# Two-layer mixer network with routed mixture-of-experts blocks, weights streamed through slots

A Trainium2 kernel in Tile, and a series of changes to it. Each change is traced through the code, then its result is given.

The kernel runs two layers, each a group of sequence mixers, an output projection and a block of 16 routed experts; layer 0 covers 512 columns and layer 1 only 256. Weights stream from DRAM in tiles of 8 KiB per partition through the 22 `slab` slots, which they share with activations, and `issue` keeps `live[0]` unfinished weight tiles requested ahead. In `moe`, tokens are gathered into rounds of 128 slots by one-hot matmuls in layer 1 and in layer 0's first round, or by indirect DMA in layer 0's later rounds, then pass through `gate_up`, `turned` and `down`, and are scattered back into `X`. TensorE does the matmuls and transposes into PSUM tags of one to three banks, while ScalarE and VectorE evacuate them and, with GPSIMD, combine. Data dependencies, `tc.issue_after` edges, and slots handed out in the order of first writes in the code give the order.

## The inputs

The reference program's inputs, by name, type and shape:

~~~text
x: float32 [1, 256, 1024]
c: float32 [1, 1024]
ctx: float32 [1, 256, 1024]
c_ctx: float32 [1024]
ada_w: float32 [2, 1024, 6144]
ada_b: float32 [2, 6144]
norm_mix: float32 [2, 1024]
norm_ffn: float32 [2, 1024]
w_in: float32 [2, 1024, 3584]
hgrn_lb_logits: float32 [2, 2, 256]
hgrn_norm: float32 [2, 256]
conv_w: float32 [2, 3, 256]
ret_decay_logit: float32 [2, 2, 4]
ret_norm: float32 [2, 256]
q_norm: float32 [2, 64]
k_norm: float32 [2, 64]
w_out: float32 [2, 1024, 1024]
router_group_w: float32 [2, 1024, 4]
router_group_b: float32 [2, 4]
router_expert_w: float32 [2, 1024, 16]
router_expert_b: float32 [2, 16]
expert_w_gate: float32 [2, 16, 1024, 512]
expert_w_up: float32 [2, 16, 1024, 512]
expert_w_down: float32 [2, 16, 512, 1024]
~~~

## The kernel

This version passes the check below. Parts that the changes do not touch are left out, as marked.

~~~python
from contextlib import ExitStack, nullcontext
from itertools import islice
import numpy as np
import concourse.bass as bass
import concourse.tile as tile
from concourse import mybir
from concourse.bass import ds
F32 = mybir.dt.float32
F32R = mybir.dt.float32r
BF16 = mybir.dt.bfloat16
I32 = mybir.dt.int32
U8 = mybir.dt.uint8
AF = mybir.ActivationFunctionType
OP = mybir.AluOpType
AX = mybir.AxisListType
D = 1024
NX = 256
NT = 512
DEPTH = 2
KT = D // 128
NE = 16
DE = 512
EPS = 1e-6
BLOCKS = ((2, 3, 3, 2), (2, 2, 2, 2))
EARLY = 2
SCJ = [6, 4]
KUV = [[[1, 1]], [[0, 1], [2, 1], [4, 1], [6, 1], [1, 1], [5, 1]]]
TGS = (("a",), ("a", "pj"))
MOVES = [[25, 1], [30, -2], [29, 3], [42, 2]]
AHO = [[0, 1, 2], [-1, 0, 1, 2]]
AHEAD = [[0, 1, 2, 3, 4, 5, 6, 7, 8, 9, 10, 11, 12], [8, 9, 10, 11, 12]]
PRE = [[[], []], [[1], []]]
PST = [[[8], [12]], [[8], []]]
TG = (("a",), ("pj",), ("m", "m"), "m")
MW = [[1, 1, 2, 1, 1, 2, 2, 1, 1, 2], [3, 2, 2, 1, 1, 1, 2, 1, 1, 2]]
FILL = [[0, 1, 2], 0]
NSLAB = 22
ADAP = [0, 4, 0, 0, 3, 2, 4, 3, 0, 0, 0, 0, 0, 0]
AS = 5
SJ = 4
SF = ('pf', 1, 7)
NTT = 6
LIVE = [[5, 6, 4, 7, 14, 14, 15, 11, 8], [5, 5, 8, 11, 15, 18, 12]]
SPLIT = [['VG', 'VV', 'VG', 'VG', 'VG', 'VG', 'VG', 'VG', 'VV', 'VG', 'VG', 'VG', 'VG', 'VG'], ['VG', 'VG', 'VG', 'VG', 'VG', 'VG', 'VG', 'VG', 'VG', 'VG', 'VG', 'VG', 'VG', 'GV']]
V_ADAB, V_NMIX, V_NFFN, V_LB, V_HN, V_RN, V_CONV = 0, 48, 56, 64, 72, 74, 76
V_ROUT, V_QN, V_KN, V_DEC, V_RB = 82, 338, 402, 466, 474
V_END = 494
C_ID, C_SEL1, C_MEAN, C_LATE = 0, 128, 132, 164
C_BONE, C_COS, C_SIN, C_SEL20, C_PAR, C_SLOT = 164, 292, 356, 420, 440, 446
C_TOK, C_EXP, C_LOW, C_TRI, C_LEV = 542, 550, 570, 586, 714
C_END = 842
def host_consts():
    p = np.arange(128)
    c = np.zeros((128, C_END), np.float32)
    c[:, C_ID:C_ID + 128] = np.eye(128)
    c[:, C_BONE:C_BONE + 128] = (p[:, None] // 64 == p[None, :] // 64) / 64.0
    c[:, C_SEL1] = p % 32 == 0
    inv = (10000.0 ** (-np.arange(16, dtype=np.float32) / np.float32(16))).astype(np.float32)
    for ch in range(2):
        t = np.arange(128) + ch * 128
        row, col = (t // 64).astype(np.float32), (t % 64).astype(np.float32)
        ang = np.concatenate([row[:, None] * inv, col[:, None] * inv], -1).astype(np.float32)
        c[:, C_COS + 32 * ch:C_COS + 32 * ch + 32] = np.cos(ang)
        c[:, C_SIN + 32 * ch:C_SIN + 32 * ch + 32] = np.sin(ang)
# ... lines 65 to 82 left out
def build(tc, xT, cT, vec, cst, ada, w_in, w_out, wg, wu, wd, outT, es, dbg=None):
    nc = tc.nc
    dbg = dbg or {}
    V, S, G, T = nc.vector, nc.scalar, nc.gpsimd, nc.tensor
    con = es.enter_context(tc.tile_pool(name="con", bufs=1))
    slab = es.enter_context(tc.tile_pool(name="slab", bufs=NSLAB))
    wk = es.enter_context(tc.tile_pool(name="wk", bufs=2))
    psp = es.enter_context(tc.tile_pool(name="ps", bufs=4, space=bass.MemoryType.PSUM))
    drm = es.enter_context(tc.tile_pool(name="drm", bufs=1, space=bass.MemoryType.DRAM))
    cnt = [0]
    def nm(s):
        cnt[0] += 1
        return f"{s}_{cnt[0]}"
    def sl(shape, dt=F32, name="s"):
        return slab.tile([128] + list(shape), dt, name=nm(name), tag="s")
    PSB = {"pj": 3, "h": 2, "m": 2, "a": 1}
    def ps(tag, shape=(512,), name="ps"):
        return psp.tile([128] + list(shape), F32, name=nm(name), tag=tag, bufs=PSB[tag])
    TB = {"t": NTT}
    def wt(shape, tag, dt=F32, bufs=None):
        if tag in TB:
            return wk.tile([128, 516], dt, name=nm(tag), tag=tag, bufs=TB[tag])[:, :shape[0]]
        return wk.tile([128] + list(shape), dt, name=nm(tag), tag=tag, **({"bufs": bufs} if bufs else {}))
    def tap(name, ap, idx=None):
        if name in dbg:
            nc.scalar.dma_start(dbg[name] if idx is None else dbg[name][idx], ap)
    def mm(out, lhsT, rhs, start, stop, **kw):
        return T.matmul(out, lhsT, rhs, start=start, stop=stop, **kw)
    def act(out, in_, f=AF.Copy, **kw):
        return S.activation(out, in_, f, **kw)
    def tt(out, a, b, op, eng=V):
        return eng.tensor_tensor(out, a, b, op=op)
    cs_raw = con.tile([128, KT, 2], F32, name="cs_raw")
    nc.scalar.dma_start(cs_raw, cT)
    cb = con.tile([128, C_LATE], F32, name="cb")
    vs = con.tile([128, DEPTH, V_ROUT], F32, name="vs")
    vb = con.tile([128, V_END - V_ROUT], F32, name="vb")
    mk = con.tile([128, 7, 128], U8, name="mk")
    def load_x():
        t = [sl([8, 256], name="X") for _ in range(2)]
        for s in range(2):
            nc.sync.dma_start(t[s], xT[s])
        return lambda j, s: t[s][:, j]
    X0 = load_x()
    va = con.tile([128, V_NFFN], F32, name="va")
    nc.scalar.dma_start(cb, cst[:, :C_LATE])
    nc.scalar.dma_start(va, vec[:, 0, :V_NFFN])
    ident = cb[:, C_ID:C_ID + 128]
    sel1 = cb[:, C_SEL1:C_SEL1 + 1]
    mean32 = cb[:, C_MEAN:C_MEAN + 32]
    cl = con.tile([128, C_TRI - C_LATE], F32, name="cl")
    par8 = con.tile([128, 2], F32, name="par8")
    def late(o, n):
        return cl[:, o - C_LATE:o - C_LATE + n]
    bone, par = late(C_BONE, 128), late(C_PAR, 2)
    epst = con.tile([128, 1], F32, name="epst")
    V.memset(epst, EPS)
    tri = con.tile([128, 128], BF16, name="tri")
    ones = con.tile([128, 128], BF16, name="ones")
    G.memset(ones, 1.0)
    onec = con.tile([128, 1], F32, name="onec")
    G.memset(onec, 1.0)
    csil = con.tile([128, KT, 2], F32, name="csil")
    csil0 = con.tile([128, 2, 32], F32, name="csil0")
    G.memset(csil0, 0.0)
    sg0 = con.tile([128, KT, 2], F32, name="sg0")
# ... lines 149 to 151 left out
    tokid = con.tile([128, 4, 2], BF16, name="tokid")
    iotok = con.tile([128, NT], F32, name="iotok")
    G.iota(iotok, pattern=[[1, NT]], base=0, channel_multiplier=0, allow_small_or_imprecise_dtypes=True)
    def layer_consts(l):
        nc.sync.dma_start(vb, vec[:, l, V_ROUT:])
# ... lines 157 to 171 left out
    def add(key, src):
        sources[key] = src
    def add_in(l, *gs):
        for g in gs:
            add(("in", l, g), w_in[l, g])
    def add_out(l):
        for g in range(4):
            add(("out", l, g), w_out[l, g])
    def add_ada(l, q, k0=0, k1=KT):
        for k in range(k0, k1):
            add(("ada", l, q, k), ada[l, q, k])
    def add_exp(l, blocks):
        for e0, together in ((e, t) for q in range(4) for t in (2 if blocks[q] == 2 else 1,) for e in range(4 * q, 4 * q + 4, t)):
            for i, (w, j) in enumerate(((wg, 8), (wu, 8), (wd, 4))):
                for h in range(2):
                    for e in range(e0, e0 + together):
                        r = w[l, e].rearrange("(p j) f -> p j f", j=j)
                        by_load = max(blocks) != min(blocks) and e >= EARLY
                        add(("exp", l, e, 2 * i + h), (w, l, e, h, j) if by_load else r[:, j // 2 * h:j // 2 * h + j // 2, :])
    def issue(n=0):
        while issued[0] < min(max(n, ended[0] + live[0]), len(plan)):
            i = issued[0]
            src = plan[i]
            if isinstance(src, tuple):
                w, l, e, h, j = src
                if e not in loaded and e in ids_at:
                    loaded[e] = nc.values_load(ids_at[e], engines=[mybir.EngineType.SP], min_val=0, max_val=NE - 1)
                if e not in loaded:
# ... lines 200 to 205 left out
    def keep(n):
        live[0] = n
        issue()
    def take(*key):
        i = where[key]
        issue(i + 1)
        return tiles.pop(i)
    def done(n=1):
        ended[0] += n
        issue()
    mods = [con.tile([128, 48, 2], F32, name=f"mods{l}") for l in range(DEPTH)]
# ... lines 217 to 237 left out
    def ada_quad(l, q, after={}):
        pm = ps("a", name="ada")
        for k in range(KT):
            w = take('ada', l, q, k)
            M = 32 if k == 0 else 2
# ... lines 243 to 259 left out
    def gains(l, scale_kind, vofs, j0=0, j1=8, a=None):
        if a is None:
            a = con.tile([128, 8, 2], F32, name=nm("gain"))
        n = j1 - j0
        V.scalar_tensor_tensor(a[:, j0:j1], mods[l][:, 8 * scale_kind + j0:8 * scale_kind + j1, :], 1.0,
                               (vs[:, l] if l or vofs != V_NMIX else va)[:, vofs + j0:vofs + j1][:, :, None].to_broadcast([128, n, 2]),
                               op0=OP.add, op1=OP.mult)
        return a
    class Rms:
        def __init__(self, X, ns, added=True):
            self.X, self.ns, self.added = X, ns, added
            if added:
                self.sq = [[wt([256], f"rstd{s}", bufs=1)] for s in range(ns)]
            else:
                self.sums = [ps("m", name="ss") for _ in range(ns)]
        def row(self, j):
            g = j % 4
            for s in range(self.ns):
# ... lines 278 to 288 left out
        def again(self, s):
            acc, last = self.sq[s]
            act(acc, self.X(0, s), AF.Square)
            for j in range(1, 7):
                act(last, self.X(j, s), AF.Square)
                tt(acc, acc, last, OP.add, G)
            act(last, self.X(7, s), AF.Square)
        def end(self, wide=True):
            n = 2 * self.ns
            pc = ps("m", [n], name="ssb")
# ... lines 299 to 325 left out
    def modulated(X, rs, gain, shift, j, out):
        for s, r in enumerate(rs):
            xn = wt([256], "t")
            tt(xn, X(j, s), r, OP.mult)
            o = out[:, s * NX:(s + 1) * NX]
            if s:
                V.tensor_scalar(o, xn, gain[:, j, s:s + 1], shift[:, j, s:s + 1], op0=OP.mult, op1=OP.add)
            else:
                act(o, xn, AF.Identity, bias=shift[:, j, s:s + 1], scale=gain[:, j, s:s + 1])
    def pair(tiles_):
        per = 8 // len(tiles_)
        return lambda j: tiles_[j // per][:, j % per]
    def eight(n, dt, name):
        per = 2048 // n if n > NX else 8
        return [sl([per, n], dt, name) for _ in range(8 // per)]
    ahead, spread, ready = {}, {}, {}
    ENG = [[tuple(V if c == "V" else G for c in e) for e in es_] for es_ in SPLIT]
    def weave(*streams):
        live = [[g, k] for g, k in streams]
        while live:
            for item in list(live):
                for _ in range(item[1]):
                    if next(item[0], "end") == "end":
                        live.remove(item)
                        break
    def run(g):
        for _ in g:
            pass
    def chain(*streams):
        for g in streams:
            yield from g
    def split_w(w, engs):
        parts = []
        for k in (0, 4):
            eng = engs[k // 4]
            t = sl([2, 4, 256], F32R, "wsp")
            act(t[:, 0], w[:, k:k + 4])
            tt(t[:, 1], w[:, k:k + 4], t[:, 0].bitcast(F32), OP.subtract, eng)
            parts.append(t)
        del w
        done()
        return (lambda k: parts[k // 4][:, 0, k % 4]), (lambda k: parts[k // 4][:, 1, k % 4])
    def mixers(l, X, sums, first, fill, deep):
        full = l == 0
        NQ = NT if full else NX
        NCQ = NQ // 128
# ... lines 372 to 385 left out
        gain = con.tile([128, 8, 2], F32, name=nm("gain"))
        SB = {"mix": None}
        def mx(k):
            if SB["mix"] is None:
                SB["mix"] = pair(eight(NQ, F32, "mix"))
            return SB["mix"](k)
# ... lines 392 to 438 left out
        def feat(n=NQ):
            p = [ps("pj", name="pf") for _ in range(2)]
            return p, [(p[c][:, :n], 'f', c, n) for c in range(2)]
        def tok(c0=0, c1=4):
            p = [ps("pj", [2, 256], name="ptk") for _ in range((c1 - c0) // 2)]
            return p, [(p[(ch - c0) // 2][:, ch % 2], 't', ch, ch % 2) for ch in range(c0, c1)]
# ... lines 445 to 456 left out
        def rows(g, zs, k0, k1):
            (whi, wlo), p = zs[g]
            for k in range(k0, k1):
                for c in range(2):
                    cs = slice(128 * c, 128 * c + 128)
                    mm(p[c], whi(k)[:, cs], hxh(k), k == 0, False)
                    mm(p[c], whi(k)[:, cs], hxl(k), False, False)
                    last = mm(p[c], wlo(k)[:, cs], hxh(k), False, k == 7)
            return last
        def forget():
            Fg = SB["F"] = sl([4, 512], name="F")
            Kp = SB["K"] = sl([4, 512], name="K")
            if not full:
                lb = con.tile([128, 2, 4], F32, name="lb")
                dl = con.tile([128, 4], F32, name="dl")
# ... lines 472 to 498 left out
        def hgrn_qi():
# ... lines 500 to 503 left out
            else:
                QQ = sl([8, NQ], name="Q")
# ... lines 506 to 514 left out
            TV = SB["TV"] = sl([2048], name="TV")
# ... lines 516 to 519 left out
        def KU(l, hp, i):
            return V if [i, hp] in KUV[l] else G
        def hgrn():
# ... lines 523 to 526 left out
            else:
                AA = sl([4, NCQ, 256], name="A")
# ... lines 529 to 537 left out
            def a_diag(h, rows=slice(0, 128), t0=0, t1=128):
                base = Am[h // 2][rows, h % 2, 0, t0:t1]
                dims = [[512, NCQ // 2], [384, 2], [1, t1 - t0]]
                return bass.AP(tensor=base.tensor, offset=base.offset, ap=[list(base.ap[0])] + dims)
            def a_off(h):
                return Am[h // 2][:, h % 2].rearrange("p (a b) t -> p a (b t)", b=2)[:, :, 128:384]
            def upd(dst, Bt, hs, B, fwd_hi, n0, n1, eng):
                v = dst[:, hs, n0:n1].rearrange("p h (n two b) -> p h n two b", two=2, b=B)
                t = Bt[:, hs, n0 // B:n1 // B].rearrange("p h (n two) -> p h n two", two=2)
                for rows, hi in ((slice(0, 64), fwd_hi), (slice(64, 128), not fwd_hi)):
                    x = v[rows, :, :, 1 if hi else 0, :]
                    y = t[rows, :, :, 0 if hi else 1][:, :, :, None].to_broadcast([64, 2, (n1 - n0) // (2 * B), B])
                    tt(x, x, y, OP.mult, eng)
            def level(hp, i):
# ... lines 552 to 561 left out
                B = 1 << i
# ... lines 563 to 596 left out
        def head_norm(hp, p, gofs, kidx):
            sq = wt([512], "t")
            act(sq[:, :NQ], p, AF.Square)
            pm = ps("m", name="hn")
            mm(pm[:, :NQ], bone, sq[:, :NQ], True, True)
            rr = wt([512], "t")
            act(rr[:, :NQ], pm[:, :NQ], AF.Sqrt, bias=epst)
            V.reciprocal(rr[:, :NQ], rr[:, :NQ])
            V.scalar_tensor_tensor(mx(kidx), p, vs[:, l, gofs + hp:gofs + hp + 1], rr[:, :NQ], op0=OP.mult, op1=OP.mult)
# ... lines 606 to 633 left out
        def att_norm():
# ... lines 635 to 670 left out
            QZ = SB["QZ"] = sl([4, NQ], name="QZ")
# ... lines 672 to 682 left out
        def attention():
            ar, QZ, KT_ = SB["ar"], SB["QZ"], SB["an"][:, 1536:2048]
            for kv in range(2):
                if full:
                    PA = [sl([6, 256], name="PT") for _ in range(2)]
                else:
                    PP = sl([8, 256], name="PT")
                    PA = [PP[:, 0:4], PP[:, 4:8]]
# ... lines 691 to 717 left out
        def ret_qk():
            RQV = SB["RQV"] = sl([2048], name="RQV")
            RQ = SB["RQ"] = RQV[:, 0:2 * NQ].rearrange("p (c n) -> p c n", c=2)
            RK = SB["RK"] = sl([4, 512], name="RK")
# ... lines 722 to 731 left out
        def ret_v():
            Vr = SB["Vr"] = SB["RQV"][:, 1024:2048].rearrange("p (c e) -> p c e", c=4)
            pv, o = tok()
            yield from project(8, o)
            for ch in range(2):
                act(Vr[:, 2 * ch:2 * ch + 2], pv[ch])
            yield
        def conv():
            CB = sl([4, NQ], name="convb")
# ... lines 741 to 766 left out
        def gates():
            SG = SB["SG"] = sl([2, NQ], name="gate")
# ... lines 769 to 778 left out
        def decays():
            lgt = con.tile([128, 3, 8], F32, name=nm("lg"))
# ... lines 781 to 808 left out
        def retention():
            Dm, RQ, RK, Vr = SB["Dm"], SB["RQ"], SB["RK"], SB["Vr"]
            for hp in range(2):
                if full:
                    PR = [sl([4, NQ], name="pr") for _ in range(2)]
                else:
                    PP = sl([8, NQ], name="pr")
                    PR = [PP[:, 0:4], PP[:, 4:8]]
# ... lines 817 to 864 left out
        def split_mix(*ks):
            for k in ks:
                act(pair(mh)(k), mx(k))
                tt(pair(ml)(k), mx(k), pair(mh)(k).bitcast(F32), OP.subtract)
                yield
# ... lines 870 to 876 left out
    class Logits:
# ... lines 878 to 891 left out
        def rows(self):
            for j in range(8):
                g = j % 4
                for s in range(self.ns):
                    last = mm(self.p[32 * g:32 * g + 32, NX * s:NX * s + NX], self.w[s][:, j], self.X(j, s), j < 4 and s == 0,
                              j >= 4 and s == self.ns - 1, skip_group_check=True)
            return last
    class Tokens:
        def __init__(self, l, X, ns, gain):
            self.X, self.ns, self.gain, self.shift = X, ns, gain, mods[l][:, 24:32, :]
            self.t = [sl([2, 1024], name="hrow") for _ in range(ns)]
            self.rows = [t[:, c] for t in self.t for c in range(2)]
        def row(self, j):
            g = wt([512], "t")
            for s in range(self.ns):
                V.tensor_scalar(g[:, NX * s:NX * s + NX], self.X(j, s), self.gain[:, j, s:s + 1], None, op0=OP.mult)
            p = ps("m", name="tp")
            for c in range(2 * self.ns):
                T.transpose(p[:, 128 * c:128 * c + 128], g[:, 128 * c:128 * c + 128], ident)
            for s in range(self.ns):
                o = self.t[s].rearrange("p c (k f) -> p c f k", k=8)[:, :, 16 * j:16 * j + 16]
# ... lines 913 to 917 left out
        def shifts(self):
            self.wide = sl([self.ns, 1024], name="shift")
            for s in range(self.ns):
                for h in range(2):
                    p = ps("m", name="sh")
                    for j in range(4):
                        T.transpose(p[:, 128 * j:128 * j + 128], self.shift[:, 4 * h + j, s:s + 1].to_broadcast([128, 128]), ident)
                    act(self.wide[:, s].rearrange("p (k f) -> p k f", k=8)[:, :, 64 * h:64 * h + 64],
                        p.rearrange("p (f k) -> p k f", k=8))
        def end(self, c, r):
            return V.scalar_tensor_tensor(self.rows[c], self.rows[c], r[:, c:c + 1], self.wide[:, c // 2], op0=OP.mult, op1=OP.add)
    def out_proj(l, mh, ml, X, gate):
# ... lines 930 to 934 left out
        for g in range(4):
            pw = [ps("pj", name="pw") for _ in range(2)]
            hi, lo = ahead.pop(g) if g in ahead else split_w(take('out', l, g), (V, G))
            if g in AHO[l] and g < 3:
                ahead[g + 1] = split_w(take('out', l, g + 1), (V, G))
            for n_, k in enumerate(order):
# ... lines 941 to 946 left out
            for c in range(2):
                j = 2 * g + c
                for s in range(ns):
                    V.scalar_tensor_tensor(X(j, s), pw[c][:, NX * s:NX * s + NX], gate[:, j, s:s + 1], X(j, s),
                                           op0=OP.mult, op1=OP.add)
                sums.row(j)
                if g < 3:
                    sums.tokens.row(j)
            if g == 0:
                sums.tokens.shifts()
        with tc.issue_after(sums.logits.rows().ins):
            sums.tokens.row(6)
            sums.tokens.row(7)
        return sums
    keep_ = [con.tile([128, 4, 16], F32, name=k) for k in ("posm", "ovc")]
    mb_ = con.tile([128, 4, 16], BF16, name="mb")
    mw_ = con.tile([128, 4, 4, 16], BF16, name="mw")
    ys = drm.tile([2 * NT + 128, 1024], F32, name="ys")
    def moe(l, X, sums, gate, filler):
# ... lines 966 to 969 left out
        most = max(nbs)
        sorted_ = most != min(nbs)
        cap0 = 32 * nbs[0]
        rounds = [(q, i) for q in range(4) for i in range(nbs[q])]
        base = [sum(nbs[:q]) for q in range(4)]
# ... lines 975 to 978 left out
        for c in range(nch):
            mm(pl[:, c, 0:20], part[:, 128 * c:128 * c + 128], late(C_SEL20, 20), True, True)
        sums.end(False)
        direct = nch == 2
        hd = None if direct else drm.tile([n, 1024], F32, name=f"hd{l}")
        hrow = tokens.rows
        def rows_of(c):
            done_ = tokens.end(c, sums.rtok)
            if not direct:
                nc.scalar.dma_start(hd[128 * c:128 * c + 128, :], hrow[c])
            return done_
        rows_of(0)
        for _ in range(8):
            next(filler, None)
        NS = 5 * nch
# ... lines 994 to 996 left out
        def part_(i, o, *shape):
            v = rw[i][:, o:o + int(np.prod(shape))]
            names = "abcd"[:len(shape)]
            return v.rearrange(f"p ({' '.join(names)}) -> p {' '.join(names)}", **dict(zip(names, shape)))
# ... lines 1001 to 1019 left out
        V.tensor_reduce(rank, eq, axis=AX.X, op=OP.add)
        V.tensor_scalar(ohg, sets(rank)[:, :, 0], 0.0, None, op0=OP.is_equal)
        mb = mb_[:, :nch]
        og = ohg[:, :, :, None].to_broadcast([128, nch, 4, 4])
        mb4 = mb.rearrange("p c (g e) -> p c g e", g=4)
        V.scalar_tensor_tensor(mb4, sets(rank)[:, :, 1:5], 2.0, og, op0=OP.is_lt, op1=OP.mult)
        pc = ps("m", [32, 16], name="cum")
        for c in range(nch):
            for d in range(c + 1):
                mm(pc[:, c], tri if d == c else ones, mb[:, d], d == 0, d == c)
        V.scalar_tensor_tensor(posm, pc[:, 0:nch], 1.0, mb, op0=OP.add, op1=OP.mult)
        def slot_of(out, e0, ne, cap):
            return tt(out, late(C_SLOT, cap)[:, None, None, :].to_broadcast([128, nch, ne, cap]),
               posm[:, :, e0:e0 + ne][:, :, :, None].to_broadcast([128, nch, ne, cap]), OP.is_equal)
        row = sl([2, 1024], name="row")
        S32 = row[:, 0, 0:nch * 2 * cap0].rearrange("p (c e s) -> p c e s", c=nch, e=2)
        last = slot_of(S32, 0, 2, cap0)
        x = row[:, 1].rearrange("p (j s) -> p j s", j=8)
        pg = [ps("pj", [4, 128], name="gx") for _ in range(2)]
        for c in range(1, nch):
            with tc.issue_after(last.ins):
                spread["H"] = rows_of(c)
        if sorted_:
            nl = NE - EARLY
            key, load = part_(3, 0, NE), part_(3, NE, NE)
            oh, ids = part_(3, 2 * NE, nl, nl), part_(3, 2 * NE + nl * nl, nl)
            big = rw_[:, 0:2].rearrange("p a b -> p (a b)")[:, 0:nch * nl * nl].rearrange("p (c r e) -> p c r e", c=nch, r=nl)
            pt = ps("m", [NE], name="cum")
            for d in range(nch):
                mm(pt, ones, mb[:, d], d == 0, d == nch - 1)
            at = late(C_SLOT, 96)
            with tc.issue_after(spread["H"].ins):
                V.scalar_tensor_tensor(key, pt, float(NE), at[:, 0:NE], op0=OP.mult, op1=OP.subtract)
            tt(oh, key[:, EARLY:][:, None, :].to_broadcast([128, nl, nl]), key[:, EARLY:][:, :, None].to_broadcast([128, nl, nl]), OP.is_ge)
            G.memset(load[:, 0:EARLY], 0.0 if nbs[0] == most else float(NE))
# ... lines 1055 to 1065 left out
            idn = con.tile([128, nl], I32, name="idn")
# ... lines 1067 to 1069 left out
            issue()
        idxf, idxi, rowt, Xg, Pm, ws, outs, W = {}, {}, {}, {}, {}, {}, {}, {}
        def first_rows(c):
            hv = hrow[c].rearrange("p (j f) -> p j f", j=8)
            for j in range(8):
                last = mm(pg[j // 4][:, j % 4], hv[:, j], S32.rearrange("p c e s -> p c (e s)")[:, c, 0:128],
                          c == 0 and j % 4 == 0, c == nch - 1, skip_group_check=True)
            return last
        for c in range(nch):
            last = first_rows(c)
        with tc.issue_after(last.ins):
            for _ in filler:
                pass
        copied = V.tensor_copy(x[:, 0:4], pg[0])
        last = act(x[:, 4:8], pg[1])
        Xg[0] = x
        if direct:
            rowt[1] = sl([2, 1024], name="row")
        keep(LIVE[l][5])
        def by_load(v):
            tt(big, v[:, :, EARLY:][:, :, None, :].to_broadcast([128, nch, nl, nl]), oh[:, None].to_broadcast([128, nch, nl, nl]), OP.mult)
            V.tensor_reduce(v[:, :, EARLY:], big, axis=AX.X, op=OP.add)
        if sorted_:
            V.tensor_scalar(load, load, float(full_), float(32 * (most - min(nbs))), op0=OP.is_le, op1=OP.mult)
            V.tensor_scalar(load, load, float(32 * min(nbs)), None, op0=OP.add)
            tt(over, posm, load[:, None, :].to_broadcast([128, nch, NE]), OP.is_gt)
            with tc.issue_after(copied.ins):
                by_load(posm)
        else:
            V.tensor_scalar(over, posm, float(cap0), None, op0=OP.is_gt)
        def slots(q):
            nb = nbs[q]
            QS = 128 * nb
            Sq = wt([4 * 384], "S", BF16, bufs=1)[:, :nch * QS].rearrange("p (c s) -> p c s", c=nch)
            slot_of(Sq.rearrange("p c (e s) -> p c e s", e=4), 4 * q, 4, 32 * nb)
            p = ps("m", [256, 2], name="ix")
            for r_ in range(nb):
                for c in range(nch):
                    mm(p[:, r_], Sq[:, c, 128 * r_:128 * r_ + 128], tokid[:, c], c == 0, c == nch - 1)
            a = wt([nb, 2], f"ixa{nb}", bufs=2)
            V.tensor_copy(a, p[:, 0:nb])
            fx, ix = wt([nb], f"ixf{nb}", bufs=3), wt([nb], f"ixi{nb}", I32, bufs=3)
            V.scalar_tensor_tensor(fx, a[:, :, 0], 128.0, a[:, :, 1], op0=OP.mult, op1=OP.add)
            V.tensor_scalar(fx, fx, -128.0, None, op0=OP.add)
            V.tensor_scalar(ix, fx, 0.0, None, op0=OP.max)
            for r_ in range(nb):
                idxf[base[q] + r_] = fx[:, r_:r_ + 1]
                idxi[base[q] + r_] = ix[:, r_:r_ + 1]
            return Sq
        def gather(r):
            rowt[r] = sl([2, 1024], name="row")
            nc.gpsimd.indirect_dma_start(out=rowt[r][:, 0], out_offset=None, in_=hd[:, :],
                                         in_offset=bass.IndirectOffsetOnAxis(ap=idxi[r], axis=0))
        S0 = slots(0)
        if not direct:
            gather(1)
        V.tensor_reduce(top, lgx, axis=AX.X, op=OP.max)
        tt(lgx, lgx, top.to_broadcast([128, NS, 4]), OP.subtract)
        with tc.issue_after(last.ins):
            act(lgx, lgx, AF.Exp)
        V.tensor_copy(e_, sets(lgx)[:, :, 1:5])
# ... lines 1131 to 1143 left out
        NP = 3
        if not direct:
            NP = 4
# ... lines 1147 to 1152 left out
        V.tensor_copy(mw[:, :, 0], comb16)
        tt(rest16, comb16, mw[:, :, 0], OP.subtract)
        V.tensor_copy(mw[:, :, 1], rest16)
        tt(rest16, rest16, mw[:, :, 1], OP.subtract)
        V.tensor_copy(mw[:, :, 2], rest16)
        novr = wt([1], "novr")
        V.tensor_reduce(novr, over, axis=AX.XY, op=OP.add)
        pf = ps("m", name="nov")
        mm(pf[0:1, 0:1], novr, onec, True, True)
        flag = con.tile([1, 1], I32, name=nm("flag"))
        V.tensor_copy(flag, pf[0:1, 0:1])
        NR = len(rounds)
        by_dma, ysl, yrow, behind = 0 if direct else NR - 2, {}, [], [None]
        def weigh(q, Sq):
            nb = nbs[q]
            for r_ in range(nb):
                p = ps("m", [NP, 4], name="ww")
                for c in range(nch):
                    mm(p, Sq[:, c, 128 * r_:128 * r_ + 128], mw_[:, c, 0:NP, 4 * q:4 * q + 4], c == 0, c == nch - 1)
                w = wt([1], "wsl", bufs=6)
                jk = wt([4, 4], "wslj", bufs=2)
                eo = C_EXP + (0 if nb == 3 else 12) + 4 * r_
                tt(jk[:, 0:NP], p, late(eo, 4)[:, None, :].to_broadcast([128, NP, 4]), OP.mult)
                V.tensor_reduce(w, jk[:, 0:3], axis=AX.XY, op=OP.add)
                ws[base[q] + r_] = w
                if base[q] + r_ < by_dma:
                    fx = idxf[base[q] + r_]
                    y, yi = wt([3], "ysl", bufs=2), wt([1], "ysi", I32, bufs=6)
                    V.tensor_reduce(y[:, 0:1], jk[:, 3], axis=AX.X, op=OP.add)
                    V.tensor_scalar(y[:, 1:2], late(C_TOK + 1, 1), float(2 * NT + 256), None, op0=OP.add)
                    V.scalar_tensor_tensor(y[:, 1:2], fx, 0.0, y[:, 1:2], op0=OP.is_lt, op1=OP.mult)
                    V.scalar_tensor_tensor(y[:, 2:3], fx, 2.0, y[:, 0:1], op0=OP.mult, op1=OP.add)
                    tt(yi, y[:, 1:2], y[:, 2:3], OP.add)
                    ysl[base[q] + r_] = yi
        def fetch(r):
            q, i = rounds[r]
            if i == 0:
                weigh(q, slots(q) if q else S0)
            if r > 1 and not direct:
                gather(r)
            if r > 1 and r % 2 and direct:
                rowt[(r + 1) // 2] = sl([2, 1024], name="row")
        def mark(r):
            P = wt([NT], "t", F32R)[:, :n]
            V.tensor_scalar(P, iotok[:, :n], idxf[r], None, op0=OP.is_equal)
            Pm[r] = P
        def place(r):
            if direct:
                S = wt([nch * 128], "t").rearrange("p (c s) -> p c s", c=nch)
                slot_of(S.rearrange("p c (e s) -> p c e s", e=2), 2 * r, 2, cap0)
                x = rowt[(r + 1) // 2][:, r % 2].rearrange("p (j s) -> p j s", j=8)
            else:
                row = rowt.pop(r)
                x = row[:, 1].rearrange("p (j s) -> p j s", j=8)
                rv = row[:, 0].rearrange("p (j f) -> p j f", j=8)
            for hf in range(2):
                p = ps(TG[2][hf], [4, 128], name="gx")
                for j in range(4):
                    if direct:
                        for c in range(nch):
                            mm(p[:, j], hrow[c].rearrange("p (j f) -> p j f", j=8)[:, 4 * hf + j], S[:, c], c == 0, c == nch - 1)
                    else:
                        T.transpose(p[:, j], rv[:, 4 * hf + j], ident)
                if hf:
                    act(x[:, 4:8], p)
                else:
                    V.tensor_copy(x[:, 0:4], p)
            Xg[r] = x
            if r >= by_dma:
                mark(r)
        def experts(r):
            q, i = rounds[r]
            return [4 * q + (4 * i + b) // nbs[q] for b in range(4)]
        def columns(r):
            eb = experts(r)
            if eb[0] == eb[1] and eb[2] == eb[3]:
                return [(0, 64, eb[0]), (64, 64, eb[2])]
            return [(32 * b, 32, eb[b]) for b in range(4)]
        def finish(r, *pieces):
            for e in set(experts(r)):
                if r == NR - 1 or e not in experts(r + 1):
                    for i in pieces:
                        W[e][i] = None
                        done()
        def gate_up(r):
            eb = experts(r)
            for e in sorted(set(eb)):
                if e not in W:
                    W[e] = [take('exp', l, e, i) for i in range(6)]
            x = Xg.pop(r)
            pg, pu = ps("pj", name="g"), ps("pj", name="u")
            for pt, base in ((pg, 0), (pu, 2)):
# ... lines 1245 to 1254 left out
        def turned(hs):
            p = ps(TG[3], name="hT")
            for jj in range(4):
                behind[0] = T.transpose(p[:, 128 * jj:128 * jj + 128], hs.rearrange("p (f e) -> p f e", e=4)[:, :, jj], ident)
            hT = wt([512], "t").rearrange("p (a b) -> p a b", a=4)
            act(hT, p.rearrange("p (a b) -> p a b", a=4))
            return hT
        def down(r, hT):
# ... lines 1263 to 1270 left out
            finish(r, 5)
            w = ws.pop(r)
            if r < by_dma:
                if r % 2 == 0:
# ... lines 1275 to 1277 left out
                V.tensor_scalar(o[:, 512:1024], pd[1], w, None, op0=OP.mult)
                nc.gpsimd.indirect_dma_start(out=ys[:, :], out_offset=bass.IndirectOffsetOnAxis(ap=ysl.pop(r), axis=0),
                                             in_=o, in_offset=None)
                return
            ohl = sl([2, 1024], F32R, "o")
            for nn in range(2):
                fs = slice(512 * nn, 512 * nn + 512)
                act(ohl[:, 0, fs], pd[nn], AF.Copy, scale=w)
                V.scalar_tensor_tensor(ohl[:, 1, fs], pd[nn], w, ohl[:, 0, fs].bitcast(F32),
                                       op0=OP.mult, op1=OP.subtract)
            outs[r] = ohl
        def scatter(rlist, tags=None, sums=None):
            tags = tags or TGS[l]
            for j in range(8):
# ... lines 1292 to 1300 left out
                if sums:
                    sums.row(j)
                if j == 7:
                    for r in rlist:
                        outs.pop(r), Pm.pop(r)
                yield
        def collect(tags=None):
# ... lines 1308 to 1316 left out
            for j in range(8):
                p = ps(tags[j % len(tags)], name="sct")
                for c in range(nch):
                    with tc.issue_after(behind[0].ins):
                        T.transpose(p[:, 128 * c:128 * c + 128], yt[c][:, 0, 128 * j:128 * j + 128], ident)
                for s in range(ns):
                    V.scalar_tensor_tensor(X(j, s), p[:, NX * s:NX * s + NX], gate[:, j, s:s + 1], X(j, s),
# ... lines 1324 to 1326 left out
        fetch(1)
        if not by_dma:
            mark(0)
        pend, sc = [], iter(())
        for r in range(NR):
            if r >= NR - 2 and l + 1 < DEPTH:
                keep(LIVE[l][9 - NR + r])
            hs = gate_up(r)
            if r == 1:
                keep(LIVE[l][6])
            if r + 2 < NR:
                fetch(r + 2)
            if r + 1 < NR:
                place(r + 1)
            if by_dma:
                hs = turned(hs)
                if r == NR - 1:
                    run(sc)
            else:
# ... lines 1346 to 1349 left out
            if r < by_dma:
                if r == by_dma - 1:
                    sc = collect(TG[1] + TGS[l])
                    next(sc)
                continue
            pend.append(r)
            if len(pend) == 2 and r < NR - 1:
                run(sc)
                sc, pend = scatter(pend), []
        run(sc)
        sums = Rms(X, ns) if l + 1 < DEPTH else None
        if sums:
            ready[0] = split_w(take('in', l + 1, 0), ENG[l + 1][0])
        run(scatter(pend, TG[1], sums))
        rv = nc.values_load(flag[0:1, 0:1], min_val=0, max_val=2 * NT)
        with tc.If(rv > 0):
            hx = sl([2, 1024], name="fh")
            wb = [sl([2048], name="fw") for _ in range(2)]
            hs, hT, wc = wt([512], "t"), wt([512], "t"), wt([1], "novr")
            pa, pb, pd = ps("m", name="fa"), ps("m", name="fb"), [ps("h", name="fd") for _ in range(2)]
            with tc.For_i(0, NE, 1) as e:
                for c in range(nch):
                    if not direct:
                        nc.sync.dma_start(hx[:, 0], hd[128 * c:128 * c + 128, :])
                    hv = (hrow[c] if direct else hx[:, 0]).rearrange("p (j f) -> p j f", j=8)
                    for hf in range(2):
                        for j in range(4):
                            T.transpose(pd[hf][:, 128 * j:128 * j + 128], hv[:, 4 * hf + j], ident)
                        V.tensor_copy(hx[:, 1, 512 * hf:512 * hf + 512], pd[hf])
                    for w_, p in ((wg, pa), (wu, pb)):
                        src = w_[l, ds(e, 1)].rearrange("a (p j) f -> p (a j) f", j=8)
                        for hf in range(2):
                            w = wb[hf].rearrange("p (j f) -> p j f", j=4)
                            nc.sync.dma_start(w, src[:, 4 * hf:4 * hf + 4, :])
                            for j in range(4):
                                k = 4 * hf + j
                                mm(p, hx[:, 1, 128 * k:128 * k + 128], w[:, j], k == 0, k == 7)
                    act(hs, pa, AF.Silu)
                    tt(hs, hs, pb, OP.mult)
                    for jj in range(4):
                        T.transpose(pa[:, 128 * jj:128 * jj + 128], hs.rearrange("p (f e) -> p f e", e=4)[:, :, jj], ident)
                    V.tensor_copy(hT, pa)
                    src = wd[l, ds(e, 1)].rearrange("a (p j) d -> p (a j) d", j=4)
                    for hf in range(2):
                        w = wb[hf].rearrange("p (j d) -> p j d", j=2)
                        nc.sync.dma_start(w, src[:, 2 * hf:2 * hf + 2, :])
                        for j in range(2):
                            jj = 2 * hf + j
                            for nn in range(2):
                                mm(pd[nn], hT[:, 128 * jj:128 * jj + 128], w[:, j, 512 * nn:512 * nn + 512], jj == 0, jj == 3)
                    V.tensor_copy(wc, ovc[:, c, ds(e, 1)])
                    for nn in range(2):
                        V.tensor_scalar(hx[:, 0, 512 * nn:512 * nn + 512], pd[nn], wc, None, op0=OP.mult)
                    s = c // 2
                    for hf, p in ((0, pa), (1, pb)):
                        for j in range(4):
                            o = 512 * hf + 128 * j
                            T.transpose(p[:, 128 * j:128 * j + 128], hx[:, 0, o:o + 128], ident)
                            xs = X(4 * hf + j, s)[:, 128 * (c % 2):128 * (c % 2) + 128]
                            V.scalar_tensor_tensor(xs, p[:, 128 * j:128 * j + 128], gate[:, 4 * hf + j, s:s + 1], xs,
                                                   op0=OP.mult, op1=OP.add)
            if sums:
# ... lines 1412 to 1414 left out
    def nothing(*_):
        return iter(())
    consts = late_consts()
    def first0(half):
        if half == 0:
            ada_half(0)
        if half == 1:
            ada_half(1)
            next(consts)
        if half == 2:
            run(consts)
        return iter(())
    ada11 = ada_quad(1, 1, {0: SJ, 3: 'rs', AS: SF})
    def first1(half):
        if half < 0:
            layer_consts(1)
        return islice(ada11, AS) if half < 0 else iter(())
    def tap_x(name, X):
        for k in range(8):
            for s in range(2):
                tap(name, X(k, s), (slice(None), k, slice(NX * s, NX * s + NX)))
# ... lines 1436 to 1457 left out
    for i, d in MOVES:
        keys.insert(i + d, keys.pop(i))
    for key in keys:
        where[key] = len(plan)
        plan.append(sources[key])
    keep(LIVE[0][0])
    sums = Rms(X0, 2, False)
    for j in range(8):
        sums.row(j)
    mh, ml = mixers(0, X0, sums, first0, lambda i: (nothing(), ada_quad(0, 1), ada_quad(0, 2), nothing())[FILL[0][i]], LIVE[0])
    X = load_x()
    keep(LIVE[0][3])
    sums = out_proj(0, mh, ml, X, mods[0][:, 16:24, :])
    tap_x("x1", X)
    keep(LIVE[0][4])
    sums = moe(0, X, sums, mods[0][:, 40:48, :], ada_quad(1, 0))
    tap_x("x2", X)
    keep(LIVE[1][0])
    mh, ml = mixers(1, X, sums, first1, lambda i: chain(ada11, ada_quad(1, 2, {0: SF})) if i == FILL[1] else nothing(), LIVE[1])
    keep(LIVE[1][3])
    sums = out_proj(1, mh, ml, X, mods[1][:, 16:24, :])
    keep(LIVE[1][4])
    moe(1, X, sums, mods[1][:, 40:48, :], nothing())
    for j in range(8):
# ... lines 1482 to 1521 left out
_ORDER = ['xT', 'cT', 'vec', 'cst', 'ada', 'w_in', 'w_out', 'wg', 'wu', 'wd']
def kernel(**inputs):
# ... lines 1524 to 1529 left out
    for name in _ORDER:
        a = host[name]
        arrays[f"in_{name}_dram"] = a
        args.append(nc.dram_tensor(f"in_{name}_dram", a.shape, mybir.dt.from_np(a.dtype), kind="ExternalInput").ap())
    args.append(nc.dram_tensor("out_0_dram", (128, 8, NX), F32, kind="ExternalOutput").ap())
# ... lines 1535 to 1540 left out
~~~

## The check

Each version is built for the chip and then run in the instruction-level simulator with its race detector on. The run must end, and the outputs must be finite and agree with the reference within bounds. A version can fail by a data race (a PSUM bank conflict among them), a semaphore race, a deadlock, NaN or inf, wrong values, a read of memory that it has not written, or a refusal by the build. The simulator fills memory that was never written with NaN and refuses most reads of bytes that still belong to an earlier tile. Tile gives a tile its slot at its first write; tiles of one tag take their slots in the order in which the code first writes them, while other ready work may be reordered; a deadlock over slots is found when the kernel is built.

## Change 1, to the kernel above

~~~diff
--- before.py
+++ after.py
@@ -40,7 +40,7 @@
 SJ = 4
 SF = ('pf', 1, 7)
 NTT = 6
-LIVE = [[5, 6, 4, 7, 14, 14, 15, 11, 8], [5, 5, 8, 11, 15, 18, 12]]
+LIVE = [[5, 6, 4, 7, 14, 14, 15, 11, 8], [5, 5, 8, 11, 17, 15, 12]]
 SPLIT = [['VG', 'VV', 'VG', 'VG', 'VG', 'VG', 'VG', 'VG', 'VV', 'VG', 'VG', 'VG', 'VG', 'VG'], ['VG', 'VG', 'VG', 'VG', 'VG', 'VG', 'VG', 'VG', 'VG', 'VG', 'VG', 'VG', 'VG', 'GV']]
 V_ADAB, V_NMIX, V_NFFN, V_LB, V_HN, V_RN, V_CONV = 0, 48, 56, 64, 72, 74, 76
 V_ROUT, V_QN, V_KN, V_DEC, V_RB = 82, 338, 402, 466, 474
~~~

In `LIVE[1]`, the layer-1 weight-prefetch depth set by `keep(LIVE[1][4])` before `moe` goes from 15 to 17, and the depth set inside it by `keep(LIVE[l][5])` goes from 18 to 15. Two things are to be checked: whether 17 weight tiles fit `NSLAB` beside `X`, `hrow`, `shift`, `row` and `rowt[1]`, and whether depth 15 still lets every `take` in `gate_up` obtain its tiles.

Layer 1 works on `NX` = 256 columns, so `X`, `hrow` and `shift` hold one slot each of 22. The 17 weights of `keep(LIVE[1][4])` make 20, and `row`, first written by `slot_of(S32, 0, 2, cap0)`, is the 21st. `keep(LIVE[l][5])` with 15 then issues nothing, because `issued[0]` already stands at `ended[0] + 17`. `rowt[1]` is first written in `place(1)`, after `gate_up(0)`; even with all 17 weights and `shift` still counted it would be the 22nd. Seventeen weights fit.

`add_exp` lays two experts together, so a round uses 12 tiles. Round 0 takes 12 of the 17 issued. When its 12 are done, depth 15 carries issue to tile 27, past round 1's tiles 13 to 24. When those are done, `LIVE[1][6]` = 12 carries it to 36, the last tile of round 2.

No `take` depends on the depth in any case: it calls `issue(i + 1)`, and the bound is `max(n, ended[0] + live[0])`. Each replacement takes a slot whose matmuls precede it in the code.

Verdict: it passes the check.

Result: the version passed the check.

## Change 2, to the kernel above

~~~diff
--- before.py
+++ after.py
@@ -1032,9 +1032,9 @@
             return tt(out, late(C_SLOT, cap)[:, None, None, :].to_broadcast([128, nch, ne, cap]),
                posm[:, :, e0:e0 + ne][:, :, :, None].to_broadcast([128, nch, ne, cap]), OP.is_equal)
         row = sl([2, 1024], name="row")
-        S32 = row[:, 0, 0:nch * 2 * cap0].rearrange("p (c e s) -> p c e s", c=nch, e=2)
+        S32 = (wt([512], "t") if direct else row[:, 0])[:, 0:nch * 2 * cap0].rearrange("p (c e s) -> p c e s", c=nch, e=2)
         last = slot_of(S32, 0, 2, cap0)
-        x = row[:, 1].rearrange("p (j s) -> p j s", j=8)
+        x = row[:, 0 if direct else 1].rearrange("p (j s) -> p j s", j=8)
         pg = [ps("pj", [4, 128], name="gx") for _ in range(2)]
         for c in range(1, nch):
             with tc.issue_after(last.ins):
~~~

On the `direct` path, `S32` moves from `row[:, 0]` to a tile of tag "t", and the gathered `x` moves from `row[:, 1]` to `row[:, 0]`. Two things are to be checked: whether the "t" tile keeps its `S32` contents within `NTT` slots until the last `first_rows` matmul has read it, and whether `row` still gets a slab slot with its first write now at the `x` copies.

On the `direct` path `nch` is 2 and `cap0` is 64, so `S32` covers 256 of the 512 columns from `wt([512], "t")`, and `slot_of` writes all of them. The readers are the matmuls of `first_rows(0)` and `first_rows(1)`. Between its creation and those calls layer 1 makes no other "t" tile: `rows_of(1)` works in `hrow`, the filler is `nothing()`, and `sorted_` is false for (2, 2, 2, 2). `mark(0)` and `place(1)` come later. The pool passes the slot on only after both readers, and neither waits for a later "t" tile, so the contents hold.

`row` is now first written by `V.tensor_copy(x[:, 0:4], pg[0])`. No weight is issued between its old and new first write, since `keep(LIVE[l][5])` follows the copies. Held there are 15 weights, `X`, `hrow` and `shift`, 18 slots, so `row` is the 19th of 22. The two copies fill all 8 x 128 columns of `row[:, 0]`, which `Xg[0]` names; `row[:, 1]` has neither writer nor reader in layer 1.

Verdict: it passes the check.

Result: the version passed the check.

## Change 3, to the kernel above

~~~diff
--- before.py
+++ after.py
@@ -40,7 +40,7 @@
 SJ = 4
 SF = ('pf', 1, 7)
 NTT = 6
-LIVE = [[5, 6, 4, 7, 14, 14, 15, 11, 8], [5, 5, 8, 11, 15, 18, 12]]
+LIVE = [[5, 6, 4, 7, 14, 14, 15, 11, 8], [5, 5, 8, 11, 17, 18, 12]]
 SPLIT = [['VG', 'VV', 'VG', 'VG', 'VG', 'VG', 'VG', 'VG', 'VV', 'VG', 'VG', 'VG', 'VG', 'VG'], ['VG', 'VG', 'VG', 'VG', 'VG', 'VG', 'VG', 'VG', 'VG', 'VG', 'VG', 'VG', 'VG', 'GV']]
 V_ADAB, V_NMIX, V_NFFN, V_LB, V_HN, V_RN, V_CONV = 0, 48, 56, 64, 72, 74, 76
 V_ROUT, V_QN, V_KN, V_DEC, V_RB = 82, 338, 402, 466, 474
~~~

The entry `LIVE[1][4]`, the number of weight tiles kept live on entering the layer-1 `moe`, rises from 15 to 17, while `LIVE[1][5]` stays at 18. Two things are to be checked: whether 17 weight tiles leave enough of the `NSLAB` slots for `row` and `rowt[1]` in first-write order, and whether each slot that an earlier-issued weight tile awaits is freed by work not waiting behind it.

`X`, `hrow` and `shift` hold three slots, the 17 weights make 20, and `row` is the 21st. `keep(LIVE[l][5])` with 18 adds one weight, the 22nd. `shift` goes once `tokens.end` has read it for both rows. `gate_up(0)` finishes eight tiles and eight replace them, so 18 weights, `X`, `hrow` and `row` make 21, and `rowt[1]`, first written in `place(1)`, gets the last slot.

Number the weights from 1. Tiles 19 to 26 need no slots beyond those of `shift` and those freed by `gate_up(0)`, which needs only `row` and tiles 1 to 8. Tiles 27 to 30 await nothing later than `down(0)`. `row` has lost its last reader by then, so round 0's `o` is the 22nd.

Tiles 31 to 38 await `gate_up(1)`, which reads `rowt[1][:, 1]`, already written. `place(2)` writes `rowt[1][:, 0]`, in a slot already held, so its "m" banks drain, `turned` gets one, and `down(1)` frees four tiles for the next `o`. Every awaited slot is freed by work ahead of the waiter.

Verdict: it passes the check.

Result: the version passed the check.

## Change 4, to the kernel above

~~~diff
--- before.py
+++ after.py
@@ -1082,6 +1082,14 @@
                 pass
         copied = V.tensor_copy(x[:, 0:4], pg[0])
         last = act(x[:, 4:8], pg[1])
+        if direct:
+            parts = [sl([nch, 1024], F32R, name="hrow") for _ in range(2)]
+            for c in range(nch):
+                with tc.issue_after(last.ins):
+                    act(parts[0][:, c], hrow[c])
+                with tc.issue_after(copied.ins):
+                    tt(parts[1][:, c], hrow[c], parts[0][:, c].bitcast(F32), OP.subtract)
+            hrow = None
         Xg[0] = x
         if direct:
             rowt[1] = sl([2, 1024], name="row")
@@ -1198,21 +1206,32 @@
             Pm[r] = P
         def place(r):
             if direct:
-                S = wt([nch * 128], "t").rearrange("p (c s) -> p c s", c=nch)
-                slot_of(S.rearrange("p c (e s) -> p c e s", e=2), 2 * r, 2, cap0)
-                x = rowt[(r + 1) // 2][:, r % 2].rearrange("p (j s) -> p j s", j=8)
-            else:
-                row = rowt.pop(r)
-                x = row[:, 1].rearrange("p (j s) -> p j s", j=8)
-                rv = row[:, 0].rearrange("p (j f) -> p j f", j=8)
+                if r % 2:
+                    k = min(2, NR - r)
+                    S = wt([nch * 128 * k], "t", F32R).rearrange("p (c s) -> p c s", c=nch)
+                    slot_of(S.rearrange("p c (e s) -> p c e s", e=2 * k), 2 * r, 2 * k, cap0)
+                    xs = rowt[(r + 1) // 2].rearrange("p a (j s) -> p j a s", j=8)
+                    for b in range(4):
+                        p = ps(TG[2][b % 2], [2, k, 128], name="gx")
+                        for j in range(2):
+                            for c in range(nch):
+                                for i in range(2):
+                                    mm(p[:, j], parts[i][:, c].rearrange("p (j f) -> p j f", j=8)[:, 2 * b + j], S[:, c],
+                                       i == j == c == 0, i == 1 and c == nch - 1, skip_group_check=True)
+                        if b % 2:
+                            act(xs[:, 2 * b:2 * b + 2, 0:k], p)
+                        else:
+                            V.tensor_copy(xs[:, 2 * b:2 * b + 2, 0:k], p)
+                Xg[r] = rowt[(r + 1) // 2][:, (r - 1) % 2].rearrange("p (j s) -> p j s", j=8)
+                mark(r)
+                return
+            row = rowt.pop(r)
+            x = row[:, 1].rearrange("p (j s) -> p j s", j=8)
+            rv = row[:, 0].rearrange("p (j f) -> p j f", j=8)
             for hf in range(2):
                 p = ps(TG[2][hf], [4, 128], name="gx")
                 for j in range(4):
-                    if direct:
-                        for c in range(nch):
-                            mm(p[:, j], hrow[c].rearrange("p (j f) -> p j f", j=8)[:, 4 * hf + j], S[:, c], c == 0, c == nch - 1)
-                    else:
-                        T.transpose(p[:, j], rv[:, 4 * hf + j], ident)
+                    T.transpose(p[:, j], rv[:, 4 * hf + j], ident)
                 if hf:
                     act(x[:, 4:8], p)
                 else:
@@ -1369,9 +1388,11 @@
             pa, pb, pd = ps("m", name="fa"), ps("m", name="fb"), [ps("h", name="fd") for _ in range(2)]
             with tc.For_i(0, NE, 1) as e:
                 for c in range(nch):
-                    if not direct:
+                    if direct:
+                        tt(hx[:, 0], parts[0][:, c].bitcast(F32), parts[1][:, c].bitcast(F32), OP.add)
+                    else:
                         nc.sync.dma_start(hx[:, 0], hd[128 * c:128 * c + 128, :])
-                    hv = (hrow[c] if direct else hx[:, 0]).rearrange("p (j f) -> p j f", j=8)
+                    hv = hx[:, 0].rearrange("p (j f) -> p j f", j=8)
                     for hf in range(2):
                         for j in range(4):
                             T.transpose(pd[hf][:, 128 * j:128 * j + 128], hv[:, 4 * hf + j], ident)
~~~

On the `direct` path, `hrow` is split into two F32R tiles `parts`, `place` gathers two rounds per odd `r`, and the overflow loop rebuilds rows from `parts`. Two things are to be checked: whether both `parts` tiles fit the `NSLAB` slots beside the weights under `LIVE[1][5]`, and whether the single start flag per `p` bank and the new `Xg` halves give each round its own rows.

Where `parts` is first written, 15 weights, `X`, `hrow`, `shift` and `row` hold 19 slots, and the two tiles make 21 of 22. `hrow` has its last readers in the split and `shift` in `tokens.end`, so the three weights added by `keep(LIVE[l][5])` find slots. After `gate_up(0)` has released `row`, 18 weights, `X` and `parts` make 21 and `rowt[1]` is the 22nd. Round 0's `o` waits for `gate_up(1)`, which needs only issued weights and `rowt[1]`. `place(2)` writes no slab tile and no "m" bank, so `down(1)` follows and frees four more.

`j`, `c` and `i` all start at 0, so `i == j == c == 0` is true for the first matmul of each `p` alone. By the Trainium skill's PSUM page that start clears the bank's written bits, so `j` = 1 first overwrites its own columns and then accumulates. `slot_of` marks experts `2 * r` to `2 * r + 3`: 128 columns for round `r`, then 128 for `r + 1`. `(r - 1) % 2` picks half 0 for odd rounds and half 1 for even ones, and at `r` = 7 `k` is 1.

Verdict: it passes the check.

Result: the version passed the check.

## Change 5, on top of change 2

~~~diff
--- before.py
+++ after.py
@@ -1083,8 +1083,7 @@
         copied = V.tensor_copy(x[:, 0:4], pg[0])
         last = act(x[:, 4:8], pg[1])
         Xg[0] = x
-        if direct:
-            rowt[1] = sl([2, 1024], name="row")
+        parts = []
         keep(LIVE[l][5])
         def by_load(v):
             tt(big, v[:, :, EARLY:][:, :, None, :].to_broadcast([128, nch, nl, nl]), oh[:, None].to_broadcast([128, nch, nl, nl]), OP.mult)
@@ -1196,23 +1195,48 @@
             P = wt([NT], "t", F32R)[:, :n]
             V.tensor_scalar(P, iotok[:, :n], idxf[r], None, op0=OP.is_equal)
             Pm[r] = P
+        def paired(r):
+            if r == 1:
+                S = wt([nch * 128], "t").rearrange("p (c s) -> p c s", c=nch)
+                slot_of(S.rearrange("p c (e s) -> p c e s", e=2), 2, 2, cap0)
+                Xg[1] = row[:, 1].rearrange("p (j s) -> p j s", j=8)
+                for hf in range(2):
+                    p = ps(TG[2][hf], [4, 128], name="gx")
+                    for j in range(4):
+                        for c in range(nch):
+                            mm(p[:, j], hrow[c].rearrange("p (j f) -> p j f", j=8)[:, 4 * hf + j], S[:, c], c == 0, c == nch - 1)
+                    (act if hf else V.tensor_copy)(Xg[1][:, 4 * hf:4 * hf + 4], p)
+                parts.extend(sl([nch, 1024], F32R, name="hrow") for _ in range(2))
+                for c in range(nch):
+                    act(parts[0][:, c], hrow[c])
+                    tt(parts[1][:, c], hrow[c], parts[0][:, c].bitcast(F32), OP.subtract)
+            elif r % 2 == 0:
+                S = wt([nch * 256], "t", F32R).rearrange("p (c s) -> p c s", c=nch)
+                slot_of(S.rearrange("p c (e s) -> p c e s", e=4), 2 * r, 4, cap0)
+                t = sl([2, 1024], name="row")
+                xs = t.rearrange("p a (j s) -> p j a s", j=8)
+                for b in range(4):
+                    p = ps(TG[2][b % 2], [2, 2, 128], name="gx")
+                    for j in range(2):
+                        for c in range(nch):
+                            for i in range(2):
+                                mm(p[:, j], parts[i][:, c].rearrange("p (j f) -> p j f", j=8)[:, 2 * b + j], S[:, c],
+                                   i == j == c == 0, i == 1 and c == nch - 1, skip_group_check=True)
+                    (act if b % 2 else V.tensor_copy)(xs[:, 2 * b:2 * b + 2], p)
+                for i in range(2):
+                    Xg[r + i] = t[:, i].rearrange("p (j s) -> p j s", j=8)
         def place(r):
             if direct:
-                S = wt([nch * 128], "t").rearrange("p (c s) -> p c s", c=nch)
-                slot_of(S.rearrange("p c (e s) -> p c e s", e=2), 2 * r, 2, cap0)
-                x = rowt[(r + 1) // 2][:, r % 2].rearrange("p (j s) -> p j s", j=8)
-            else:
-                row = rowt.pop(r)
-                x = row[:, 1].rearrange("p (j s) -> p j s", j=8)
-                rv = row[:, 0].rearrange("p (j f) -> p j f", j=8)
+                paired(r)
+                mark(r)
+                return
+            row = rowt.pop(r)
+            x = row[:, 1].rearrange("p (j s) -> p j s", j=8)
+            rv = row[:, 0].rearrange("p (j f) -> p j f", j=8)
             for hf in range(2):
                 p = ps(TG[2][hf], [4, 128], name="gx")
                 for j in range(4):
-                    if direct:
-                        for c in range(nch):
-                            mm(p[:, j], hrow[c].rearrange("p (j f) -> p j f", j=8)[:, 4 * hf + j], S[:, c], c == 0, c == nch - 1)
-                    else:
-                        T.transpose(p[:, j], rv[:, 4 * hf + j], ident)
+                    T.transpose(p[:, j], rv[:, 4 * hf + j], ident)
                 if hf:
                     act(x[:, 4:8], p)
                 else:
~~~

On the `direct` path, `paired` gathers round 1 into `row[:, 1]`, splits `hrow` into F32R `parts`, and gathers later rounds in pairs; `fetch` and the overflow loop are unchanged. Two things are to be checked: whether `parts`, the pair tiles and the still-used `hrow` fit `NSLAB` under `LIVE[1]`, and whether the `rowt` tiles that `fetch` still creates are legal when nothing writes them.

Number layer 1's expert weights from 1, 12 to a round. `live[0]` is 18 until `keep(LIVE[l][6])`, which follows `gate_up(1)`. The `done` calls of `gate_up(1)` therefore carry issue to 20 + 18 = 38, all ahead of `paired(2)`'s `t` in tag order. When `gate_up(1)` has run, tiles 21 to 38 want 18 slots, and `X`, both `parts`, round 0's `o` and `hrow`, which the overflow loop still reads, want five. That is 23 for 22 slots, so weight 38 waits and `t` stands behind it.

In `paired(2)`, `b` = 0 and 1 fill both "m" banks, which drain only into `t`. Round 1's `turned` needs an "m" bank behind them, so `down(1)` has no `hT` and tiles 21 to 24 stay. Tiles from 25 on serve rounds 2 and 3, whose rows are `t`. Round 0's `o` stays until it is scattered with round 1's. From there no slab slot is released.

The `rowt` tiles from `fetch` are harmless: a slot comes with the first write, and nothing writes them. The slab circle deadlocks the build.

Verdict: it deadlocks.

Result: the version deadlocked.

~~~text
DeadlockException: Deadlock detected!
Tile S_1258_8133 (needed by I-8134, InstTensorTensor from kernel.py::114) is waiting for a slot of tag 'S' of pool 'wk' (bufs=1); all of that tag's slots are held by S_1190_7827.
Tile gx_1173_7726 (needed by I-7727, InstMatmult from kernel.py::110) is waiting for a slot of tag 'm' of pool 'ps' (bufs=2); all of that tag's slots are held by gx_1171_7706, gx_1172_7716.
Tile sct_1204_7869 (needed by I-7870, InstMatmult from kernel.py::110) is waiting for a slot of tag 'a' of pool 'ps' (bufs=1); all of that tag's slots are held by sct_1202_7857.
[cut]
~~~

## Change 6, on top of change 2

~~~diff
--- before.py
+++ after.py
@@ -40,7 +40,7 @@
 SJ = 4
 SF = ('pf', 1, 7)
 NTT = 6
-LIVE = [[5, 6, 4, 7, 14, 14, 15, 11, 8], [5, 5, 8, 11, 15, 18, 12]]
+LIVE = [[5, 6, 4, 7, 14, 14, 15, 11, 8], [5, 5, 8, 11, 17, 15, 12]]
 SPLIT = [['VG', 'VV', 'VG', 'VG', 'VG', 'VG', 'VG', 'VG', 'VV', 'VG', 'VG', 'VG', 'VG', 'VG'], ['VG', 'VG', 'VG', 'VG', 'VG', 'VG', 'VG', 'VG', 'VG', 'VG', 'VG', 'VG', 'VG', 'GV']]
 V_ADAB, V_NMIX, V_NFFN, V_LB, V_HN, V_RN, V_CONV = 0, 48, 56, 64, 72, 74, 76
 V_ROUT, V_QN, V_KN, V_DEC, V_RB = 82, 338, 402, 466, 474
@@ -1083,8 +1083,7 @@
         copied = V.tensor_copy(x[:, 0:4], pg[0])
         last = act(x[:, 4:8], pg[1])
         Xg[0] = x
-        if direct:
-            rowt[1] = sl([2, 1024], name="row")
+        parts = []
         keep(LIVE[l][5])
         def by_load(v):
             tt(big, v[:, :, EARLY:][:, :, None, :].to_broadcast([128, nch, nl, nl]), oh[:, None].to_broadcast([128, nch, nl, nl]), OP.mult)
@@ -1190,29 +1189,52 @@
                 weigh(q, slots(q) if q else S0)
             if r > 1 and not direct:
                 gather(r)
-            if r > 1 and r % 2 and direct:
-                rowt[(r + 1) // 2] = sl([2, 1024], name="row")
         def mark(r):
             P = wt([NT], "t", F32R)[:, :n]
             V.tensor_scalar(P, iotok[:, :n], idxf[r], None, op0=OP.is_equal)
             Pm[r] = P
+        def paired(r):
+            if r == 1:
+                S = wt([nch * 128], "t").rearrange("p (c s) -> p c s", c=nch)
+                slot_of(S.rearrange("p c (e s) -> p c e s", e=2), 2, 2, cap0)
+                Xg[1] = row[:, 1].rearrange("p (j s) -> p j s", j=8)
+                for hf in range(2):
+                    p = ps(TG[2][hf], [4, 128], name="gx")
+                    for j in range(4):
+                        for c in range(nch):
+                            mm(p[:, j], hrow[c].rearrange("p (j f) -> p j f", j=8)[:, 4 * hf + j], S[:, c], c == 0, c == nch - 1)
+                    (act if hf else V.tensor_copy)(Xg[1][:, 4 * hf:4 * hf + 4], p)
+                parts.extend(sl([nch, 1024], F32R, name="hrow") for _ in range(2))
+                for c in range(nch):
+                    act(parts[0][:, c], hrow[c])
+                    tt(parts[1][:, c], hrow[c], parts[0][:, c].bitcast(F32), OP.subtract)
+            elif r % 2 == 0:
+                S = wt([nch * 256], "t", F32R).rearrange("p (c s) -> p c s", c=nch)
+                slot_of(S.rearrange("p c (e s) -> p c e s", e=4), 2 * r, 4, cap0)
+                t = sl([2, 1024], name="row")
+                xs = t.rearrange("p a (j s) -> p j a s", j=8)
+                for b in range(4):
+                    p = ps(TG[2][b % 2], [2, 2, 128], name="gx")
+                    for j in range(2):
+                        for c in range(nch):
+                            for i in range(2):
+                                mm(p[:, j], parts[i][:, c].rearrange("p (j f) -> p j f", j=8)[:, 2 * b + j], S[:, c],
+                                   i == j == c == 0, i == 1 and c == nch - 1, skip_group_check=True)
+                    (act if b % 2 else V.tensor_copy)(xs[:, 2 * b:2 * b + 2], p)
+                for i in range(2):
+                    Xg[r + i] = t[:, i].rearrange("p (j s) -> p j s", j=8)
         def place(r):
             if direct:
-                S = wt([nch * 128], "t").rearrange("p (c s) -> p c s", c=nch)
-                slot_of(S.rearrange("p c (e s) -> p c e s", e=2), 2 * r, 2, cap0)
-                x = rowt[(r + 1) // 2][:, r % 2].rearrange("p (j s) -> p j s", j=8)
-            else:
-                row = rowt.pop(r)
-                x = row[:, 1].rearrange("p (j s) -> p j s", j=8)
-                rv = row[:, 0].rearrange("p (j f) -> p j f", j=8)
+                paired(r)
+                mark(r)
+                return
+            row = rowt.pop(r)
+            x = row[:, 1].rearrange("p (j s) -> p j s", j=8)
+            rv = row[:, 0].rearrange("p (j f) -> p j f", j=8)
             for hf in range(2):
                 p = ps(TG[2][hf], [4, 128], name="gx")
                 for j in range(4):
-                    if direct:
-                        for c in range(nch):
-                            mm(p[:, j], hrow[c].rearrange("p (j f) -> p j f", j=8)[:, 4 * hf + j], S[:, c], c == 0, c == nch - 1)
-                    else:
-                        T.transpose(p[:, j], rv[:, 4 * hf + j], ident)
+                    T.transpose(p[:, j], rv[:, 4 * hf + j], ident)
                 if hf:
                     act(x[:, 4:8], p)
                 else:
@@ -1369,9 +1391,11 @@
             pa, pb, pd = ps("m", name="fa"), ps("m", name="fb"), [ps("h", name="fd") for _ in range(2)]
             with tc.For_i(0, NE, 1) as e:
                 for c in range(nch):
-                    if not direct:
+                    if direct:
+                        tt(hx[:, 0], parts[0][:, c].bitcast(F32), parts[1][:, c].bitcast(F32), OP.add)
+                    else:
                         nc.sync.dma_start(hx[:, 0], hd[128 * c:128 * c + 128, :])
-                    hv = (hrow[c] if direct else hx[:, 0]).rearrange("p (j f) -> p j f", j=8)
+                    hv = hx[:, 0].rearrange("p (j f) -> p j f", j=8)
                     for hf in range(2):
                         for j in range(4):
                             T.transpose(pd[hf][:, 128 * j:128 * j + 128], hv[:, 4 * hf + j], ident)
~~~

On the `direct` path, `paired` splits `hrow` into F32R `parts` after round 1 and gathers later rounds in pairs, `rowt` allocations go, the overflow loop reads `parts`, and `LIVE[1]` becomes 17 then 15. Two things are to be checked: whether `parts` and `t` obtain slab slots beside the prefetched weights, and whether each `Xg` entry is filled with its own experts' rows before `gate_up` pops it.

Number the expert weights from 1. After `gate_up(0)`, depth 15 reaches tile 23, so tiles 9 to 23, `X`, `hrow` and `row` hold 18 slots. `parts` makes 20, and `hrow` leaves after the split. With `down(0)` finished, tiles 13 to 27, `X`, `row`, `parts` and `o` make 20. After `gate_up(1)` `row` is gone: tiles 21 to 35, `X`, `parts` and `o` hold 19, and `paired(2)`'s `t` is the 20th of 22. Its copies therefore drain the two "m" banks, `turned` gets one, and `down(1)` proceeds. From there the depth is 12: with `X`, `parts`, two `t` and four `o` the sum is 21.

`Xg[0]` comes from `first_rows`. `paired(1)` marks experts 2 and 3 into `row[:, 1]`. `paired(2)` marks four experts from `2 * r` = 4, so `t[:, 0]` holds 4 and 5 and `t[:, 1]` holds 6 and 7, rounds 2 and 3. `paired(4)` and `paired(6)` fill the other four. `place(r + 1)` precedes `gate_up(r + 1)` in the loop, so each pop finds its own rows.

Verdict: it passes the check.

Result: the version passed the check.

## Change 7, on top of change 6

~~~diff
--- before.py
+++ after.py
@@ -40,7 +40,7 @@
 SJ = 4
 SF = ('pf', 1, 7)
 NTT = 6
-LIVE = [[5, 6, 4, 7, 14, 14, 15, 11, 8], [5, 5, 8, 11, 17, 15, 12]]
+LIVE = [[5, 6, 4, 7, 14, 14, 15, 11, 8], [5, 5, 8, 11, 17, 18, 12]]
 SPLIT = [['VG', 'VV', 'VG', 'VG', 'VG', 'VG', 'VG', 'VG', 'VV', 'VG', 'VG', 'VG', 'VG', 'VG'], ['VG', 'VG', 'VG', 'VG', 'VG', 'VG', 'VG', 'VG', 'VG', 'VG', 'VG', 'VG', 'VG', 'GV']]
 V_ADAB, V_NMIX, V_NFFN, V_LB, V_HN, V_RN, V_CONV = 0, 48, 56, 64, 72, 74, 76
 V_ROUT, V_QN, V_KN, V_DEC, V_RB = 82, 338, 402, 466, 474
~~~

The entry `LIVE[1][5]`, the number of weight tiles kept live in the layer-1 `moe` from the first gather until `keep(LIVE[l][6])`, rises from 15 to 18. Two things are to be checked: whether 18 weight tiles leave slab slots for both `parts` tiles while `X`, `hrow` and `row` are held, and whether the weights issued by `done` in `gate_up(0)` get slots without needing work behind `parts`.

Number the expert weights from 1. After `gate_up(0)`, tiles 9 to 26, `X`, `hrow` and `row` hold 21 slots. The first `parts` tile is the 22nd; the second gets one of tiles 9 to 12 from `down(0)`, which does not read `parts`, and `hrow` then leaves. Tiles 19 to 26 need no more than the slots of tiles 1 to 8, freed by matmuls ahead of `parts`. Both places hold.

What decides is `t` in `paired(2)`. `gate_up(1)` runs its `done` calls before `keep(LIVE[l][6])`, so depth 18 carries issue to 38, ahead of `t`. Tiles 21 to 38, `X`, two `parts` and round 0's `o` are then 22 slots, and `t` gets none.

`b` = 0 and 1 hold both "m" banks, which drain only into `t`. Round 1's `turned` needs an "m" bank behind them, so `down(1)` lacks `hT` and tiles 21 to 24 stay. Tiles 25 to 38 serve rounds 2 and 3, whose rows are `t`; `o` awaits its partner, round 1's `o`, for `scatter`; `X` and `parts` have later readers. The build deadlocks.

Verdict: it deadlocks.

Result: the version deadlocked.

~~~text
DeadlockException: Deadlock detected!
Tile S_1256_8131 (needed by I-8132, InstTensorTensor from kernel.py::114) is waiting for a slot of tag 'S' of pool 'wk' (bufs=1); all of that tag's slots are held by S_1189_7826.
Tile gx_1172_7725 (needed by I-7726, InstMatmult from kernel.py::110) is waiting for a slot of tag 'm' of pool 'ps' (bufs=2); all of that tag's slots are held by gx_1170_7705, gx_1171_7715.
Tile sct_1203_7868 (needed by I-7869, InstMatmult from kernel.py::110) is waiting for a slot of tag 'a' of pool 'ps' (bufs=1); all of that tag's slots are held by sct_1201_7856.
[cut]
~~~
